# A change to a kernel

A Trainium2 kernel in Tile. Each change is traced through the code before it is run; then its result is given, and at the end why.

## The inputs

From the reference program:

~~~python
D_MODEL = 1024
BATCH = 1
SEQ = 512
DEPTH = 2
CTX_LEN = 256
GRID_W = 64
N_EVEN = (DEPTH + 1) // 2
N_ODD = DEPTH // 2
DEEPNORM_ALPHA = (2.0 * DEPTH) ** 0.25
DEEPNORM_BETA = (8.0 * DEPTH) ** -0.25
LN_EPS = 1e-5
RMS_EPS = 1e-6
N_MOD = 9
D_FF = 2816
MACARON_WEIGHT = 0.5
GDN_HEADS = 4
GDN_HEAD_DIM = 128
GDN_WIDTH = GDN_HEADS * GDN_HEAD_DIM
GDN_CONV = 5
GDN_CHUNK = 64
CONV_CH = D_MODEL // 2
CONV_WIDTH = 31
EVEN_SPLITS = (3 * GDN_WIDTH, 4 * GDN_WIDTH, 4 * GDN_WIDTH + 4 * GDN_HEADS)
EVEN_IN = 4 * GDN_WIDTH + 4 * GDN_HEADS + 2 * CONV_CH
EVEN_OUT = GDN_WIDTH + CONV_CH
ATT_HEADS = 8
ATT_KV_HEADS = 2
ATT_GROUP = ATT_HEADS // ATT_KV_HEADS
ATT_HEAD_DIM = 128
ATT_BLOCK = 128
ROPE_THETA = 10000.0
ODD_IN = (ATT_HEADS + 2 * ATT_KV_HEADS) * ATT_HEAD_DIM
ODD_OUT = ATT_HEADS * ATT_HEAD_DIM
kernel_name = "hybrid_gdn_conformer_gqa_dit_block"
~~~

The reference program's inputs, by name, type and shape:

~~~text
x: float32 [1, 512, 1024]
c: float32 [1, 1024]
ctx: float32 [1, 256, 1024]
c_ctx: float32 [1024]
ada_w: float32 [2, 1024, 9216]
ada_b: float32 [2, 9216]
ln_g: float32 [2, 3, 1024]
ln_b: float32 [2, 3, 1024]
ffn_w_gu: float32 [2, 2, 1024, 5632]
ffn_w_down: float32 [2, 2, 2816, 1024]
even_w_in: float32 [1, 1024, 3088]
even_qkv_conv: float32 [1, 5, 1536]
gdn_a_log: float32 [1, 2, 4]
gdn_dt_bias: float32 [1, 2, 4]
gdn_out_norm: float32 [1, 128]
cf_dw_conv: float32 [1, 31, 512]
cf_dw_bias: float32 [1, 512]
cf_ln_g: float32 [1, 512]
cf_ln_b: float32 [1, 512]
even_w_out: float32 [1, 1024, 1024]
attn_w_in: float32 [1, 1024, 1536]
attn_q_norm: float32 [1, 128]
attn_k_norm: float32 [1, 128]
attn_w_out: float32 [1, 1024, 1024]
~~~

## The kernel

This version passes the check below. Parts that the changes do not touch are left out, as marked.

~~~python
import contextlib
import heapq
import math
import numpy as np
import concourse.bass as bass
import concourse.bacc as bacc
import concourse.tile as tile
from concourse import mybir
F32 = mybir.dt.float32
F32R = mybir.dt.float32r
I32 = mybir.dt.int32
AF = mybir.ActivationFunctionType
ALU = mybir.AluOpType
PSUM = bass.MemoryType.PSUM
DRAM = bass.MemoryType.DRAM
class Tile:
    def __init__(self, name, shape, dt, pool, tag):
        self.name, self.shape, self.dt, self.pool, self.tag = name, list(shape), dt, pool, tag
        self.first = self.last = self.made = self.slot = None
        self.left = 0
        self.seen = []
class View:
    __slots__ = ("tile", "ap", "how")
    def __init__(self, tile, ap, how=()):
        self.tile, self.ap, self.how = tile, ap, how
    @property
    def shape(self):
        return self.ap.shape
    @property
    def dtype(self):
        return self.ap.dtype
    def __getitem__(self, i):
        return View(self.tile, self.ap[i], self.how + (("__getitem__", (i,), {}),))
    def _do(self, f, *a, **k):
        return View(self.tile, getattr(self.ap, f)(*a, **k), self.how + ((f, a, k),))
    def rearrange(self, *a, **k):
        return self._do("rearrange", *a, **k)
    def bitcast(self, *a):
        return self._do("bitcast", *a)
    def to_broadcast(self, *a):
        return self._do("to_broadcast", *a)
    def real(self):
        v = self.tile.made
        for f, a, k in self.how:
            v = getattr(v, f)(*a, **k)
        return v
# ... lines 47 to 72 left out
    def __init__(self, prog, name):
        self.prog, self.name = prog, name
    def __getattr__(self, f):
        return lambda *a, **k: self.prog.record(self.name, f, a, k)
SILU, EXP = 1, 2
SETS = {AF.Silu: SILU, AF.Exp: EXP, AF.Tanh: SILU | EXP}
def cols(v):
    return math.prod(v.shape[1:])
class Program:
    LAT = 0.2
    SAME = {"tensor": 0.0, "vector": 0.127, "scalar": 0.15, "gpsimd": 0.107, "sync": 0.2}
    WINDOW = 3.413
    def __init__(self, slots):
        self.dry = bacc.Bacc("TRN2", target_bir_lowering=False, num_devices=1)
        self.slots = slots
        self.ops, self.tiles, self.bias, self.labels = [], [], 0, []
        for e in ("tensor", "vector", "scalar", "gpsimd", "sync"):
            setattr(self, e, Engine(self, e))
    def tile(self, shape, dt, name, pool, tag=None):
        name = f"{name}_{len(self.tiles)}"
        t = Tile(name, shape, dt, pool, tag)
        self.tiles.append(t)
        return View(t, self.dry.dram_tensor(name, list(shape), dt).ap())
    @contextlib.contextmanager
    def rank(self, n):
        old, self.bias = self.bias, self.bias + n
        yield
        self.bias = old
# ... lines 101 to 164 left out
    def order(self, look=30.0, reserve=1, ahead=30.0):
        ops = self.ops
        N = len(ops)
# ... lines 168 to 207 left out
        def fits(o):
# ... lines 209 to 211 left out
            for t in o.tiles:
                if t.tag and t.slot is None:
                    if not free[t.tag] or free[t.tag][0][0] > now:
                        return False
                    if t.first != frontier and frontier < t.first:
                        m = occ[t.tag][frontier:t.first].max()
                        if m + (reserve if o.eng == "sync" and t.tag in ("p4",) else 0) >= self.slots[t.tag]:
                            return False
            return True
        while done < N:
            moved = False
            for e in engines:
                if idle[e] > now:
                    continue
                s, r = soon[e], ready[e]
                while s and s[0][0] <= now:
                    n = heapq.heappop(s)[1]
                    heapq.heappush(r, (ops[n].pri, n))
                pick, aside, other = None, [], None
                tries = 0
                while r and tries < 60:
                    c = heapq.heappop(r)
                    o = ops[c[1]]
                    tries += 1
                    if not fits(o):
                        aside.append(c)
                        continue
                    if e == "scalar" and o.set and table and not o.set & table:
                        if other is None:
                            other = c
                            continue
                        aside.append(c)
                        continue
                    pick = c
                    break
                if other is not None:
                    if pick is None or pick[0] > other[0] + 250:
                        if pick is not None:
                            aside.append(pick)
                        pick = other
                    else:
                        aside.append(other)
                for c in aside:
                    heapq.heappush(r, c)
                if pick is None:
                    continue
                o = ops[pick[1]]
                moved = True
                cost = o.cost
                if e == "scalar" and o.set:
                    if table and not o.set & table:
                        cost += 1.28
                        table = o.set
                    else:
                        table = o.set & table if table else o.set
                for t in o.tiles:
                    if t.tag and t.slot is None:
                        t.slot = heapq.heappop(free[t.tag])[1]
                        if frontier < t.first:
                            occ[t.tag][frontier:t.first] += 1
                if e == "tensor":
                    while now >= edge:
                        warm = busy > 0.75 * self.WINDOW or warm and busy > 0.33 * self.WINDOW
                        busy, edge = 0.0, edge + self.WINDOW
                    if not warm:
# ... lines 277 to 279 left out
                o.at = len(seq)
                seq.append(o)
                idle[e] = now + cost
                o.end = now + cost
# ... lines 284 to 287 left out
                for t in o.tiles:
                    t.left -= 1
                    end_of[t] = max(end_of.get(t, 0.0), o.end)
                    if t.left == 0 and t.tag:
                        heapq.heappush(free[t.tag], (end_of[t] + self.LAT, t.slot))
                        occ[t.tag][frontier:t.last + 1] -= 1
                for u in users[o.n]:
                    q = ops[u]
                    q.wait -= 1
                    q.est = max(q.est, o.end + (self.SAME[o.eng] if q.eng == o.eng else self.LAT + 0.08 * (q.eng == "tensor")))
                    if not q.wait:
                        heapq.heappush(soon[q.eng], (q.est, u))
                if e == "tensor":
                    for x in lines:
                        while x[2] < len(x[1]) and ops[x[1][x[2]]].start is not None:
                            x[2] += 1
                while frontier < N and ops[frontier].start is not None:
                    frontier += 1
            if not moved:
                nxt = [idle[e] for e in engines if idle[e] > now]
                nxt += [soon[e][0][0] for e in engines if soon[e] and soon[e][0][0] > now]
                nxt += [x[0] for v in free.values() for x in v if x[0] > now]
                if not nxt:
                    raise ValueError(f"stuck at {frontier} of {N}: {ops[frontier].lab} {ops[frontier].f}")
                now = min(nxt)
        self.time = max(o.end for o in ops)
        return seq
    def emit(self, tc, pools, seq):
        nc = tc.nc
        real = lambda v: v.real() if isinstance(v, View) else v
        self.names = {}
        with tc.manual_schedule():
            for o in seq:
                for t in o.tiles:
                    if t.made is None:
                        k = {"tag": f"{t.tag}{t.slot}", "bufs": 1} if t.tag else {}
                        t.made = pools[t.pool].tile(t.shape, t.dt, name=t.name, **k)
                f = getattr(getattr(nc, o.eng), o.f)
                i = f(*[real(x) for x in o.a], **{k: real(x) for k, x in o.k.items()})
                self.names[o.n] = i.ins.name
CTX, LAT = 256, 512
NT = CTX + LAT
FF = 2816
NF = FF // 128
ALPHA = 4.0 ** 0.25
MAGIC = 1597463007.0
BIG = 1e30
C_ = (0, CTX, 1)
L_ = (CTX, LAT, 0)
L1 = (CTX, 256, 0)
L2 = (CTX + 256, 256, 0)
class Feat:
    def __init__(self, net, K, dt=F32, ctx=True):
        page = lambda s: net.page(dt).rearrange("p (s n) -> p s n", s=s)
        self.C = [page(4) for _ in range(K // 4)] if ctx else None
        self.L = [page(2) for _ in range(K // 2)]
        self.K = K
    def groups(self, c0, n):
        if c0 < CTX:
            return [(4 * i, t[:, :, c0:c0 + n]) for i, t in enumerate(self.C)]
        return [(2 * i, t[:, :, c0 - CTX:c0 - CTX + n]) for i, t in enumerate(self.L)]
    def at(self, k, c0, n):
        t, s = (self.C, 4) if c0 < CTX else (self.L, 2)
        c0 -= 0 if c0 < CTX else CTX
        return t[k // s][:, k % s, c0:c0 + n]
    def pages(self):
        return (self.C or []) + self.L
class Net:
    SLOTS = {"b": 8, "p4": 46, "cA": 3, "cB": 3, "gate": 3, "nwt": 3, "lnS": 6, "gt": 5, "inv": 2, "ms": 8, "kv": 2, "qv": 4, "st": 4, "mx": 8}
    def __init__(self, io, out):
        self.nc, self.io, self.out = Program(self.SLOTS), io, out
    def bank(self):
        return self.nc.tile([128, 512], F32, "b", "psum", "b")
    def page(self, dt=F32):
        return self.nc.tile([128, 1024], dt, "p4", "work", "p4")
    def small(self, shape, tag):
        return self.nc.tile(shape, F32, tag, "work", tag)
    def const(self, shape, name, dt=F32):
        return self.nc.tile(shape, dt, name, "const")
    def dram(self, shape, name):
        return self.nc.tile(shape, F32, name, "dram")
    def mm3(self, ps, a, b, start, stop):
        mm = self.nc.tensor.matmul
        mm(ps, a[0], b[0], start=start, stop=False)
        mm(ps, a[0], b[1], start=False, stop=False)
        mm(ps, a[1], b[0], start=False, stop=stop)
    def halves(self, src, hi, lo):
        self.nc.scalar.activation(hi, src, AF.Copy)
        self.nc.vector.tensor_tensor(lo, src, hi.bitcast(F32), op=ALU.subtract)
    def weight(self, src, n=128):
        raw = self.page()
        self.nc.sync.dma_start(raw.rearrange("p (k n) -> p k n", n=n), src)
        hi, lo = self.page(F32R), self.page(F32R)
        self.halves(raw, hi, lo)
        return hi.rearrange("p (k n) -> p k n", n=n), lo.rearrange("p (k n) -> p k n", n=n)
    def rows_to_cols(self, dst, parts):
        nc = self.nc
        tot = sum(p.shape[0] for p in parts)
        raw = self.page()[0:tot, 0:128]
        o = 0
        for p in parts:
            nc.sync.dma_start(raw[o:o + p.shape[0], :], p)
            o += p.shape[0]
        ps = self.bank()
        nc.tensor.transpose(ps[:, 0:tot], raw, self.ident[0:tot, 0:tot])
        nc.vector.tensor_copy(dst, ps[:, 0:tot])
    def setup(self):
        nc = self.nc
        self.cond = self.const([128, 8, 32], "cond")
        craw = self.page()[0:16, 0:128]
        nc.sync.dma_start(craw[0:8, :], self.io["c"].rearrange("o (k p) -> (o k) p", p=128))
        nc.sync.dma_start(craw[8:16, :], self.io["c_ctx"].rearrange("(k p) -> k p", p=128))
        self.ident = self.const([128, 128], "ident")
        nc.gpsimd.memset(self.ident, 0.0)
        nc.gpsimd.affine_select(self.ident, self.ident, compare_op=ALU.not_equal, fill=1.0, base=0, pattern=[[-1, 128]], channel_multiplier=1)
        nc.gpsimd.memset(self.cond, 0.0)
        ps = self.bank()
        nc.tensor.transpose(ps[:, 0:16], craw, self.ident[0:16, 0:16])
        nc.scalar.activation(self.cond[:, :, 0:2], ps[:, 0:16].rearrange("p (m k) -> p k m", m=2), AF.Silu)
        self.ones32 = self.const([128, 32], "ones32")
        nc.vector.memset(self.ones32, 1.0)
        self.sel = {}
        for T in (2, 4):
            self.sel[T] = s = self.const([128, T, 128], f"sel{T}")
            nc.vector.memset(s, 0.0)
            for q in range(4):
                nc.vector.memset(s[32 * q:32 * q + 1, q % T, :], 1.0)
        self.mods = [self.const([128, 2, 72], f"mods{l}") for l in range(2)]
        self.xa = Feat(self, 8)
    def new_x(self):
        self.xh, self.xl = Feat(self, 8, F32R), Feat(self, 8, F32R)
    def x_pair(self, k, c0, n):
        return self.xh.at(k, c0, n), self.xl.at(k, c0, n)
    def params(self):
        io = self.io
        self.adab = self.const([128, 2, 72], "adab")
        for l in range(2):
            self.rows_to_cols(self.adab[:, l, :], [io["ada_b"][l].rearrange("(r p) -> r p", p=128)])
        self.lngb = self.const([128, 96], "lngb")
        self.rows_to_cols(self.lngb, [io["ln_g"].rearrange("a b (r p) -> (a b r) p", p=128),
                                      io["ln_b"].rearrange("a b (r p) -> (a b r) p", p=128)])
        self.lnag = self.const([128, 96], "lnag")
        self.nc.vector.tensor_scalar(self.lnag, self.lngb, ALPHA, None, op0=ALU.mult)
    def load_x(self, tiles):
        nc = self.nc
        for t in tiles:
            raw = self.page()
            src = self.io["ctx"][0, 128 * t:128 * t + 128, :] if t < 2 else self.io["x"][0, 128 * (t - 2):128 * (t - 1), :]
            nc.sync.dma_start(raw, src)
            for h in range(2):
                ps = self.bank()
                for k in range(4):
                    nc.tensor.transpose(ps[:, 128 * k:128 * k + 128], raw[:, 512 * h + 128 * k:512 * h + 128 * k + 128], self.ident)
                v = ps.rearrange("p (k n) -> p k n", n=128)
                for k, dst in self.xa.groups(128 * t, 128):
                    if k // 4 == h:
                        nc.scalar.activation(dst, v[:, k % 4:k % 4 + dst.shape[1], :], AF.Copy)
    def ada(self, l, blk):
        nc = self.nc
        c0 = 2048 * blk
        nt = min(4, (9216 - c0) // 512)
        ps = self.bank()
        w = self.io["ada_w"][l].rearrange("(k p) n -> k p n", p=128)
        for k in range(8):
            for e in range(0, nt, 2):
                raw = self.page()
                nc.sync.dma_start(raw, w[k, :, c0 + 512 * e:c0 + 512 * e + 1024])
                for c in (e, e + 1):
                    nc.tensor.matmul(ps[32 * c:32 * c + 32, :], self.cond[:, k, :], raw[:, 512 * (c - e):512 * (c - e) + 512],
                                     start=k == 0, stop=k == 7, skip_group_check=True)
            yield
        P = 32 * nt
        sb = self.page()
        nc.scalar.activation(sb[0:P, 0:512], ps[0:P, :], AF.Copy)
        pt = self.bank()
        for j in range(4):
            nc.tensor.transpose(pt[:, 128 * j:128 * j + P], sb[0:P, 128 * j:128 * j + 128], self.ident[0:P, 0:P])
        m, b = self.mods[l], self.adab[:, l, :]
        o = 16 * blk
        for j in range(4):
            nc.vector.tensor_tensor(
                m[:, :, o:o + 4 * nt].rearrange("p m (c j) -> p m c j", j=4)[:, :, :, j],
                pt[:, 128 * j:128 * j + P].rearrange("p (c r) -> p r c", r=32)[:, 0:2, :],
                b[:, o:o + 4 * nt].rearrange("p (c j) -> p c j", j=4)[:, None, :, j].to_broadcast([128, 2, nt]),
                op=ALU.add)
        yield
    def adas(self, *blks):
        for l, b in blks:
            yield from self.ada(l, b)
    def chunk(self, l, i):
        return self.mods[l][:, :, 8 * i:8 * i + 8]
    def coef(self, l, i, gb=None):
        nc = self.nc
        t, s = self.chunk(l, i), self.chunk(l, i + 1)
        A = self.small([128, 2, 8], "cA")
        nc.vector.tensor_scalar(A, s, 1.0, None, op0=ALU.add)
        if gb is None:
            return A, t
        B = self.small([128, 2, 8], "cB")
        g, b = gb
        nc.vector.tensor_tensor(B, A, b[:, None, :].to_broadcast([128, 2, 8]), op=ALU.mult)
        nc.vector.tensor_tensor(B, B, t, op=ALU.add)
        nc.vector.tensor_tensor(A, A, g[:, None, :].to_broadcast([128, 2, 8]), op=ALU.mult)
        return A, B
    def half_gate(self, l, i):
        g = self.small([128, 2, 8], "gate")
        self.nc.vector.tensor_scalar(g, self.chunk(l, i), 0.5, None, op0=ALU.mult)
        return g
    def ln_cols(self, l, i):
        o = (l * 3 + i) * 8
        return (self.lngb[:, o:o + 8], self.lngb[:, 48 + o:48 + o + 8],
                self.lnag[:, o:o + 8], self.lnag[:, 48 + o:48 + o + 8])
    def rsqrt(self, y, v):
        nc = self.nc
        p, n = v.shape[0], v.shape[1]
        u = self.small([128, 128], "nwt")[0:p, 0:n]
        nc.vector.tensor_scalar(y.bitcast(I32), v.bitcast(I32), -0.5, MAGIC, op0=ALU.mult, op1=ALU.add)
        nc.vector.tensor_scalar(v, v, -0.5, None, op0=ALU.mult)
        for _ in range(3):
            nc.vector.tensor_tensor(u, y, y, op=ALU.mult)
            nc.vector.tensor_tensor(u, u, v, op=ALU.mult)
            nc.vector.scalar_tensor_tensor(y, u, 1.5, y, op0=ALU.add, op1=ALU.mult)
    def spread(self, S, T):
        ps = self.bank()
        p = S.shape[0]
        for c in range(T):
            self.nc.tensor.matmul(ps[:, 128 * c:128 * c + 128], self.sel[T if p == 128 else 4][0:p, c, :], S, start=True, stop=True)
        return ps
    def normalize(self, groups, n, eps):
        nc = self.nc
        T = n // 128
        nk = sum(g.shape[1] for g in groups)
        inv = 1.0 / (128 * nk)
        def colsum(ps, src, k, R):
            for s in range(src.shape[1]):
                for c in range(T):
                    q = (k + s) % R * T + c
                    nc.tensor.matmul(ps[32 * q:32 * q + 32, 0:128], self.ones32, src[:, s, 128 * c:128 * c + 128],
                                     start=k + s < R, stop=k + s >= nk - R, skip_group_check=True)
            return k + src.shape[1]
        ps = self.bank()
        k = 0
        for g in groups:
            k = colsum(ps, g, k, 4 // T)
        S = self.small([128, 128], "lnS")
        nc.vector.tensor_scalar(S, ps[:, 0:128], inv, None, op0=ALU.mult)
        pm = self.spread(S, T)
        ps = self.bank()
        k = 0
        for g in groups:
            s = g.shape[1]
            nc.vector.tensor_tensor(g, g, pm[:, None, 0:n].to_broadcast([128, s, n]), op=ALU.subtract)
            sq = self.page()[:, 0:s * n].rearrange("p (s n) -> p s n", n=n)
            nc.scalar.activation(sq, g, AF.Square)
            k = colsum(ps, sq, k, 1)
        P = 32 * T
        V = self.small([128, 128], "lnS")
        R = self.small([128, 128], "lnS")
# ... lines 546 to 548 left out
        for g in groups:
            nc.vector.tensor_tensor(g, g, pr[:, None, 0:n].to_broadcast([128, g.shape[1], n]), op=ALU.mult)
    def normalize_x(self, c0, n):
        self.normalize([g for _, g in self.xa.groups(c0, n)], n, 1e-5)
    def modulate(self, c0, n, cond, A, B, ag, ab):
        nc = self.nc
        for (k, z), (_, h), (_, l) in zip(*(x.groups(c0, n) for x in (self.xa, self.xh, self.xl))):
            ns = z.shape[1]
            m = self.page()[:, 0:ns * n].rearrange("p (s n) -> p s n", n=n)
            for s in range(ns):
                a, b = A[:, cond, k + s:k + s + 1], B[:, cond, k + s:k + s + 1]
                (nc.gpsimd if s % 2 else nc.vector).tensor_scalar(m[:, s], z[:, s], a, b, op0=ALU.mult, op1=ALU.add)
                nc.scalar.activation(h[:, s], z[:, s], AF.Identity, scale=a, bias=b)
            nc.vector.tensor_tensor(l, m, h.bitcast(F32), op=ALU.subtract)
            if ag is None:
                nc.gpsimd.tensor_scalar(z, z, ALPHA, 0.0, op0=ALU.mult, op1=ALU.add)
            else:
                for s in range(ns):
                    nc.gpsimd.tensor_scalar(z[:, s], z[:, s], ag[:, k + s:k + s + 1], ab[:, k + s:k + s + 1], op0=ALU.mult, op1=ALU.add)
    def residual(self, ps, m, c0, n, gate, cond):
        x = self.xa.at(m, c0, n)
        self.nc.vector.scalar_tensor_tensor(x, ps[:, 0:n], gate[:, cond, m:m + 1], x, op0=ALU.mult, op1=ALU.add)
    def ffn(self, l, i, head, body, tail, gate, then, fill, first=None):
        nc = self.nc
        wgu = self.io["ffn_w_gu"][l, i].rearrange("(k p) n -> p k n", p=128)
        wd = self.io["ffn_w_down"][l, i].rearrange("(k p) n -> k p n", p=128)
        ctx = body[0][0] < CTX
        hid = {}
        def U(j):
            if j % 2 == 0:
                hid[j // 2] = Feat(self, 4, F32R, ctx)
            return [self.weight(wgu[:, :, o + 128 * j:o + 128 * j + 128]) for o in (0, FF)]
        def Dn(g):
            return [self.weight(wd[j][:, None, :], 1024) for j in (2 * g, 2 * g + 1)]
        def up(j, chs, w):
            h = hid[j // 2]
            for c0, n, cond in chs:
                pg, pu = self.bank(), self.bank()
                for (hi, lo), ps in zip(w, (pg, pu)):
                    for k in range(8):
                        self.mm3(ps[:, 0:n], (hi[:, k, :], lo[:, k, :]), self.x_pair(k, c0, n), k == 0, k == 7)
                sg = self.page()[:, 0:n]
                nc.scalar.activation(sg, pg[:, 0:n], AF.Silu)
                nc.vector.tensor_tensor(sg, sg, pu[:, 0:n], op=ALU.mult)
                self.halves(sg, h.at(2 * (j % 2), c0, n), h.at(2 * (j % 2) + 1, c0, n))
        def down(g, chs, w):
            h = hid[g]
            for c0, n, cond in chs:
                for m in range(8):
                    ps = self.bank()
                    for e in range(2):
                        self.mm3(ps[:, 0:n], tuple(x[:, 0, 128 * m:128 * m + 128] for x in w[e]),
                                 (h.at(2 * e, c0, n), h.at(2 * e + 1, c0, n)), e == 0, e == 1)
                    self.residual(ps, m, c0, n, gate, cond)
        G = NF // 2
        w0, w1 = U(0), U(1)
        for ch in head:
            up(0, [ch], w0)
            up(1, [ch], w1)
        if first:
            first()
        gate = self.half_gate(l, gate)
        for g in range(1, G):
            up(2 * g, body, U(2 * g))
            down(g - 1, body, Dn(g - 1))
            next(fill, None)
            next(fill, None)
            if g < G - 1:
                up(2 * g + 1, body, U(2 * g + 1))
                next(fill, None)
        for _ in fill:
            pass
        w = U(NF - 1)
        if then is None:
            d = self.last_weights(l, i, gate[:, 0, :])
            for ch in tail:
                up(NF - 1, [ch], w)
                for t in range((ch[0] - CTX) // 128, (ch[0] - CTX + ch[1]) // 128):
                    self.finish(d, hid[G - 1], t)
            return
        d = None
        for ch in tail:
            up(NF - 1, [ch], w)
            d = d or Dn(G - 1)
            for c in ([ch] if ch[1] == 256 else [(ch[0], 256, ch[2]), (ch[0] + 256, 256, ch[2])]):
                down(G - 1, [c], d)
                then(c)
R_CONV = 800
class Six:
    def __init__(self, net):
        self.pages = [net.page() for _ in range(3)]
    def __getitem__(self, t):
        return self.pages[t // 2][:, 512 * (t % 2):512 * (t % 2) + 512]
    def head(self, i, h):
        return self.pages[i].rearrange("p (t c) -> p t c", t=2)[:, :, 128 * h:128 * h + 128]
class Even:
    def even_params(self):
        nc, io = self.nc, self.io
        self.qw = self.const([128, 60], "qw")
        self.rows_to_cols(self.qw, [io["even_qkv_conv"][0].rearrange("j (i p) -> (j i) p", p=128)])
        self.dw = self.const([128, 124], "dw")
        self.rows_to_cols(self.dw, [io["cf_dw_conv"][0].rearrange("j (i p) -> (j i) p", p=128)])
        nc.vector.tensor_scalar(self.dw, self.dw, 0.5, None, op0=ALU.mult)
        self.cf = self.const([128, 13], "cf")
        self.rows_to_cols(self.cf, [io["cf_dw_bias"][0].rearrange("(i p) -> i p", p=128),
                                    io["cf_ln_g"][0].rearrange("(i p) -> i p", p=128),
                                    io["cf_ln_b"][0].rearrange("(i p) -> i p", p=128),
                                    io["gdn_out_norm"]])
        ab = self.const([128, 2, 8], "ab")
        nc.sync.dma_start(ab[:, 0, :], io["gdn_a_log"][0].rearrange("d h -> (d h)")[None, :].to_broadcast([128, 8]))
        nc.sync.dma_start(ab[:, 1, :], io["gdn_dt_bias"][0].rearrange("d h -> (d h)")[None, :].to_broadcast([128, 8]))
        nc.scalar.activation(ab[:, 0, :], ab[:, 0, :], AF.Exp)
        self.expa, self.dtb = ab[:, 0, :], ab[:, 1, :]
        self.cum = [self.const([128, 128], f"cum{d}") for d in range(2)]
        self.strict = [self.const([128, 128], f"strict{d}") for d in range(2)]
        self.incl = [self.const([128, 128], f"incl{d}") for d in range(2)]
        for d in range(2):
            s = 1 if d == 0 else -1
            for t, v, fill in ((self.cum[d], 1.0, 0.0), (self.incl[d], 0.0, -BIG)):
                nc.gpsimd.memset(t, v)
                nc.gpsimd.affine_select(t, t, pattern=[[s, 128]], compare_op=ALU.is_ge, fill=fill, base=0, channel_multiplier=-s)
            nc.gpsimd.memset(self.strict[d], 0.0)
            nc.gpsimd.affine_select(self.strict[d], self.strict[d], pattern=[[-s, 128]], compare_op=ALU.is_gt, fill=BIG, base=0, channel_multiplier=s)
        self.ones = self.const([128, 128], "ones")
        nc.vector.memset(self.ones, 1.0)
        self.same = self.const([128, 128], "same")
        nc.gpsimd.memset(self.same, 1.0)
        self.band(self.same.rearrange("p (b x) -> p b x", x=16), 16, 16, 0, 8)
        self.eye16 = self.const([128, 16, 16], "eye16")
        flat = self.eye16.rearrange("p r c -> p (r c)")
        nc.gpsimd.memset(flat, 0.0)
        nc.gpsimd.memset(flat[:, 0:256:17], 1.0)
        self.pair = {}
        for s in (16, 32):
            m = self.const([128, 128], f"pair{s}")
            nc.gpsimd.memset(m, 1.0)
            v = m.rearrange("p (b e x) -> p b e x", e=2, x=s)
            for e in range(2):
                self.band(v[:, :, e, :], 2 * s, s, s * (1 - e), 64 // s)
            self.pair[s] = m
    def band(self, v, pitch, size, off, nb):
        sel = self.nc.gpsimd.affine_select
        x = v.shape[2]
        sel(v, v, pattern=[[-pitch, nb], [0, x]], compare_op=ALU.is_ge, fill=0.0, base=-off, channel_multiplier=1)
        sel(v, v, pattern=[[pitch, nb], [0, x]], compare_op=ALU.is_ge, fill=0.0, base=off + size - 1, channel_multiplier=-1)
    def proj(self, c0):
        w = self.weight(self.io["even_w_in"][0].rearrange("(k p) n -> p k n", p=128)[:, :, c0:c0 + 128])
        bC, bL = self.bank(), self.bank()
        for ps, (o, n, _) in ((bC, C_), (bL, L_)):
            for k in range(8):
                self.mm3(ps[:, 0:n], (w[0][:, k, :], w[1][:, k, :]), self.x_pair(k, o, n), k == 0, k == 7)
        return bC, bL
    def gates(self):
        nc = self.nc
        bC, bL = self.proj(2048)
        sb = self.page()
        nc.scalar.activation(sb[0:16, 0:256], bC[0:16, 0:256], AF.Copy)
        nc.scalar.activation(sb[0:16, 256:768], bL[0:16, :], AF.Copy)
        pt = self.bank()
        for t in range(6):
            nc.tensor.transpose(pt[:, 16 * t:16 * t + 16], sb[0:16, 128 * t:128 * t + 128], self.ident[0:16, 0:16])
        pv = pt[:, 0:96].rearrange("p (t c) -> p t c", c=16)
        T = lambda name: self.const([128, 6, 8], name)
        self.beta = T("beta")
        g, x, u, s, r = (self.small([128, 6, 8], "gt") for _ in range(5))
        nc.vector.tensor_tensor(x, pv[:, :, 0:8], self.dtb[:, None, :].to_broadcast([128, 6, 8]), op=ALU.add)
        nc.vector.tensor_scalar(u, x, -1.0, None, op0=ALU.mult)
        nc.vector.tensor_tensor(u, u, x, op=ALU.min)
# ... lines 717 to 727 left out
        nc.vector.tensor_tensor(x, x, r, op=ALU.add)
        nc.vector.scalar_tensor_tensor(g, x, -1.0, self.expa[:, None, :].to_broadcast([128, 6, 8]), op0=ALU.mult, op1=ALU.mult)
        nc.scalar.activation(self.beta, pv[:, :, 8:16], AF.Exp, scale=-1.0)
        nc.vector.tensor_scalar(self.beta, self.beta, 1.0, None, op0=ALU.add)
# ... lines 732 to 735 left out
        for d in range(2):
            pd = pc[:, 64 + 24 * d:88 + 24 * d]
            nc.tensor.matmul(pd, self.cum[d], g[:, :, 4 * d:4 * d + 4], start=True, stop=True)
            nc.vector.tensor_copy(self.gc[:, :, 4 * d:4 * d + 4], pd.rearrange("p (t h) -> p t h", h=4))
        nc.tensor.matmul(pc[:, 0:48], self.ones, g.rearrange("p t c -> p (t c)"), start=True, stop=True)
        nc.vector.tensor_scalar(self.ngc, self.gc, -1.0, None, op0=ALU.mult)
        self.egl, self.etail, self.ebg = T("egl"), T("etail"), T("ebg")
# ... lines 743 to 757 left out
        x, acc = self.page(), self.page()
# ... lines 759 to 801 left out
    def conv31(self, i):
        nc = self.nc
        x, acc = self.gin[i], self.page()
        a = acc[:, 0:783]
        nc.vector.tensor_scalar(a, x[:, 0:783], self.dw[:, i:i + 1], None, op0=ALU.mult)
        for j in range(1, 31):
            nc.vector.scalar_tensor_tensor(a, x[:, j:j + 783], self.dw[:, 4 * j + i:4 * j + i + 1], a, op0=ALU.mult, op1=ALU.add)
        b = self.cf[:, i:i + 1]
        nc.scalar.activation(x[:, 0:256], acc[:, 0:256], AF.Identity, bias=b)
        nc.scalar.activation(x[:, 256:768], acc[:, 271:783], AF.Identity, bias=b)
    def conformer(self):
        nc = self.nc
        self.ch, self.cl = Feat(self, 4, F32R), Feat(self, 4, F32R)
        for c0, n, _ in (C_, L_):
            self.normalize([x[:, None, c0:c0 + n] for x in self.gin], n, 1e-5)
            for i in range(4):
                x = self.gin[i][:, c0:c0 + n]
                nc.scalar.activation(x, x, AF.Silu, scale=self.cf[:, 4 + i:5 + i], bias=self.cf[:, 8 + i:9 + i])
                self.halves(x, self.ch.at(i, c0, n), self.cl.at(i, c0, n))
    def zgate(self, h):
        nc = self.nc
        bC, bL = self.proj(1536 + 128 * h)
        v = self.page()[:, 0:NT]
        nc.scalar.activation(v[:, 0:CTX], bC[:, 0:CTX], AF.Silu)
        nc.scalar.activation(v[:, CTX:NT], bL, AF.Silu)
        nc.gpsimd.tensor_scalar(v, v, self.cf[:, 12:13], 0.0, op0=ALU.mult, op1=ALU.add)
        nc.sync.dma_start(self.z[h], v)
    def token_major(self, src, dst, scale=None):
        nc = self.nc
        for t in range(6):
            ps = self.bank()
            for h in range(4):
                nc.tensor.transpose(self.hs(ps, h), self.hs(src[t], h), self.ident)
            if scale is None:
                nc.scalar.activation(dst[t], ps, AF.Copy)
            else:
                nc.vector.tensor_tensor(self.by_head(dst[t]), self.by_head(ps), self.over(scale[:, t, :]), op=ALU.mult)
    def feature_major(self, src, dst):
        nc = self.nc
        for t in range(6):
            ps = self.bank()
            for h in range(4):
                nc.tensor.transpose(self.hs(ps, h), self.hs(src[t], h), self.ident)
            nc.scalar.activation(dst[t], ps, AF.Copy)
    def hs(self, ap, h):
        return ap[:, 128 * h:128 * h + 128]
    def by_head(self, ap):
        return ap.rearrange("p (h n) -> p h n", h=4)
    def over(self, v):
        return v[:, :, None].to_broadcast([128, 4, 128])
    def each(self, m):
        return m[:, None, :].to_broadcast([128, 4, 128])
    def row(self, t, d):
        p = self.page()
        r0 = 8 * t + 4 * d
        self.nc.sync.dma_start(p[:, 0:512], self.gcd[r0:r0 + 4, :].rearrange("r x -> (r x)")[None, :].to_broadcast([128, 512]))
        return p
    def make_m(self, t, d, M):
        nc = self.nc
        p = self.row(t, d)
        E = p[:, 512:1024]
        nc.gpsimd.tensor_tensor(self.by_head(E), self.by_head(p[:, 0:512]), self.each(self.strict[d]), op=ALU.add)
        k = self.kT[t]
        ps = self.bank()
# ... lines 866 to 872 left out
    def solve16(self, M, d, n, res):
        nc = self.nc
        m = 4 * n
        P = 8 * m
# ... lines 877 to 884 left out
        A = pg[0:P, 0:256].rearrange("p (r c) -> p r c", c=16)
# ... lines 886 to 888 left out
        X = pg[0:P, 256:512].rearrange("p (r c) -> p r c", c=16)
        U = pg[0:P, 512:768].rearrange("p (r c) -> p r c", c=16)
        T = pg[0:P, 768:1024].rearrange("p (r c) -> p r c", c=16)
# ... lines 892 to 911 left out
    def spread16(self, v, dst):
        self.nc.gpsimd.tensor_tensor(dst.rearrange("p (h b c) -> p h b c", h=4, c=16),
                                     v[:, :, None, :].to_broadcast([128, 4, 8, 16]),
                                     self.same.rearrange("p (b c) -> p b c", c=16)[:, None, :, :].to_broadcast([128, 4, 8, 16]), op=ALU.mult)
# ... lines 916 to 929 left out
    def level(self, G, s):
        nc = self.nc
        U, X, Y, C = G["U"], G["X"], G["Y"], G["C"][s]
        py = self.bank()
# ... lines 934 to 944 left out
    def last_level(self, G):
        nc = self.nc
        t, d = G["id"]
        M, U, X, Y = G["M"], G["U"], G["X"], G["Y"]
        lo, hi = slice(0, 64), slice(64, 128)
        a, b = (lo, hi) if d == 0 else (hi, lo)
        sub = lambda v, h, p, c: v[p, 128 * h + c.start:128 * h + c.stop]
        kb = self.page()[:, 0:512]
        nc.gpsimd.tensor_tensor(self.by_head(kb), self.by_head(self.kt[t]), self.over(self.ebg[:, t, 4 * d:4 * d + 4]), op=ALU.mult)
        py = self.bank()
# ... lines 955 to 969 left out
        raw, ET = p[:, 0:512], p[:, 512:1024]
        nc.gpsimd.tensor_tensor(self.by_head(ET), self.by_head(raw), self.each(self.incl[d]), op=ALU.add)
        G["at"], G["qe"], G["vb"], G["kt"] = (x[:, 512 * e:512 * e + 512] for x in (self.page(), self.page()) for e in range(2))
        k, q = self.kT[t], self.qT[t]
        ps = self.bank()
# ... lines 975 to 984 left out
    def step(self, G, first, last):
        nc = self.nc
        t, d = G["id"]
        S = self.S[d]
# ... lines 989 to 1018 left out
    def merge(self, t):
# ... lines 1020 to 1029 left out
        ps = self.bank()
# ... lines 1031 to 1035 left out
        nc.vector.tensor_tensor(m, ps, z, op=ALU.mult)
        for (k, h), (_, l) in zip(self.oh.groups(128 * t, 128), self.ol.groups(128 * t, 128)):
            self.halves(self.by_head(m)[:, k:k + h.shape[1]], h, l)
    def out_part(self, w, halves, ch, gate):
        c0, n, cond = ch
        for m in range(8):
            ps = self.bank()
            for k in range(4):
                self.mm3(ps[:, 0:n], tuple(x[:, 0, 128 * m:128 * m + 128] for x in w[k]),
                         tuple(x.at(k, c0, n) for x in halves), k == 0, k == 3)
            self.residual(ps, m, c0, n, gate, cond)
    def even(self, tail, then, fill):
# ... lines 1048 to 1063 left out
        def make(r, d):
            a, b = self.page(), self.page()
            M = [a[:, 0:512], a[:, 512:1024], b[:, 0:512]]
            ids = order[r][3 * d:3 * d + 3]
            for m, g in zip(M, ids):
                groups[g] = {"id": g, "M": m}
                self.make_m(*g, m)
            inv = self.solve16((a, M[2]), d, 3, b[:, 512:896])
            for n, g in enumerate(ids):
                groups[g]["inv"] = [x[:, n] for x in inv]
# ... lines 1074 to 1096 left out
        S = self.page()
# ... lines 1098 to 1100 left out
        for n, g in enumerate(seq):
            G = groups[g]
# ... lines 1103 to 1109 left out
        for _ in fill:
            pass
        gate = self.chunk(0, 5)
# ... lines 1113 to 1127 left out
    def pages_of(self, p):
        return p.rearrange("p s n -> p (s n)")
def rope_tables():
    n = 32
    inv = np.float32(10000.0) ** (-np.arange(n, dtype=np.float32) / np.float32(n))
    pos = np.arange(LAT)
    row, col = (pos // 64).astype(np.float32), (pos % 64).astype(np.float32)
    ang = np.concatenate([row[:, None] * inv, col[:, None] * inv], axis=-1).astype(np.float32)
    return np.stack([np.cos(ang), np.sin(ang)]).astype(np.float32)
R_OUT = 400
class Odd:
    def odd_params(self):
        nc, io = self.nc, self.io
# ... lines 1141 to 1169 left out
    def squares(self, ps, v):
        sq = self.page()
        for h in range(2):
            self.nc.scalar.activation(sq[:, 128 * h:128 * h + 128], ps[:, 128 * h:128 * h + 128], AF.Square, accum_out=v[:, h:h + 1])
    def rms(self, v, r):
        self.nc.vector.tensor_scalar(v, v, 1.0 / 128, 1e-6, op0=ALU.mult, op1=ALU.add)
        self.rsqrt(r, v)
    def tok_weights(self, cb):
        w = self.io["attn_w_in"][0].rearrange("(k p) n -> p k n", p=128)
        return [self.weight(w[:, k:k + 4, 256 * cb:256 * cb + 256], 256) for k in (0, 4)]
    def tok_proj(self, w, t):
        ps = self.bank()
        for k in range(8):
            hi, lo = w[k // 4]
            self.mm3(ps[:, 0:256], self.x_pair(k, 128 * t, 128), (hi[:, k % 4, :], lo[:, k % 4, :]), k == 0, k == 7)
        return ps
    def keys(self):
# ... lines 1187 to 1189 left out
        K = []
# ... lines 1191 to 1232 left out
    def head(self, g, h, q, dst):
# ... lines 1234 to 1236 left out
        P = []
        for t in range(4):
            lhs = tuple(x[:, 128 * t:128 * t + 128] for x in (qh, ql))
            pC, pL = self.bank(), self.bank()
            self.mm3(pC[:, 0:256], lhs, (kh[:, 0:256], kl[:, 0:256]), True, True)
            self.mm3(pL, lhs, (kh[:, 256:768], kl[:, 256:768]), True, True)
            m = self.small([128, 4], "mx")
            nc.vector.tensor_reduce(m[:, 0:1], pC[:, 0:256], axis=mybir.AxisListType.X, op=ALU.max)
            nc.vector.tensor_reduce(m[:, 1:2], pL, axis=mybir.AxisListType.X, op=ALU.max)
# ... lines 1246 to 1253 left out
            nc.gpsimd.tensor_scalar(p, p, m[:, 2:3], 0.0, op0=ALU.mult, op1=ALU.add)
            P.append(p)
        po = self.bank()
        for c in range(6):
            pt = self.bank()
            for t in range(4):
                nc.tensor.transpose(pt[:, 128 * t:128 * t + 128], P[t][:, 128 * c:128 * c + 128], self.ident)
            T = self.page(F32R)
            self.halves(pt, T[:, 0:512], T[:, 512:1024])
            self.mm3(po, (self.v[c][:, 128 * g:128 * g + 128], self.v[c][:, 256 + 128 * g:384 + 128 * g]),
                     (T[:, 0:512], T[:, 512:1024]), c == 0, c == 5)
        self.halves(po, dst[0].at(h, CTX, LAT), dst[1].at(h, CTX, LAT))
    def odd(self, tail, then, fill):
        nc = self.nc
        self.odd_params()
        self.kT = [[self.page(F32R)[:, 0:NT] for _ in range(2)] for _ in range(2)]
        v = [self.page(F32R) for _ in range(3)]
        self.v = [v[t // 2][:, 512 * (t % 2):512 * (t % 2) + 512] for t in range(6)]
        self.keys()
        gate = self.chunk(1, 5)
        wo = self.io["attn_w_out"][0].rearrange("(k p) n -> k p n", p=128)
        dst = [(Feat(self, 4, F32R, False), Feat(self, 4, F32R, False)) for _ in range(2)]
        out = lambda g: [self.weight(wo[k][:, None, :], 1024) for k in range(4 * g, 4 * g + 4)]
        Q = self.queries(0)
        for c in range(4):
            if c < 3:
                Q += self.queries(c + 1)
            for h in (2 * c, 2 * c + 1):
                self.head(h // 4, h % 4, Q[h], dst[h // 4])
            if c == 1:
                with nc.rank(R_OUT):
                    self.out_part(out(0), dst[0], L_, gate)
        for _ in fill:
            pass
        w = out(1)
        self.new_x()
        for ch in tail:
            self.out_part(w, dst[1], ch, gate)
            then(ch)
class Final:
    def rows(self, cols):
        nc = self.nc
        ps = self.bank()
        nc.tensor.transpose(ps[0:8, 0:128], cols, self.ident)
        sb = self.page()[0:8, 0:128]
        nc.vector.tensor_copy(sb, ps[0:8, 0:128])
        d = self.dram([8, 128], "row")
        nc.sync.dma_start(d, sb)
        r = self.page()
        nc.sync.dma_start(r, d.rearrange("r x -> (r x)")[None, :].to_broadcast([128, 1024]))
        return r
    def param_row(self, v):
        r = self.page()
        self.nc.sync.dma_start(r, v[None, :].to_broadcast([128, 1024]))
        return r
    def last_weights(self, l, i, gate):
        nc = self.nc
        g = self.rows(gate)
        self.lnrow = [self.param_row(self.io[n][l, 2]) for n in ("ln_g", "ln_b")]
        w = []
        for j in (NF - 2, NF - 1):
            raw = self.page()
            nc.sync.dma_start(raw, self.io["ffn_w_down"][l, i, 128 * j:128 * j + 128, :])
            nc.gpsimd.tensor_tensor(raw, raw, g, op=ALU.mult)
            p = self.page(F32R), self.page(F32R)
            self.halves(raw, *p)
            w.append(p)
        return w
    def finish(self, w, h, t):
        nc = self.nc
        c0 = CTX + 128 * t
        x = self.page()
        st = self.small([128, 8], "st")
        for e in range(2):
            ps = self.bank()
            for k in range(4):
                nc.tensor.matmul(ps[:, 128 * k:128 * k + 128], self.xa.at(4 * e + k, c0, 128), self.ident, start=k == 0, stop=False)
            for j in range(2):
                c = slice(512 * e, 512 * e + 512)
                self.mm3(ps, (h.at(2 * j, c0, 128), h.at(2 * j + 1, c0, 128)), (w[j][0][:, c], w[j][1][:, c]), False, j == 1)
            nc.scalar.activation(x[:, c], ps, AF.Copy, accum_out=st[:, e:e + 1])
        nc.vector.tensor_tensor(st[:, 2:3], st[:, 0:1], st[:, 1:2], op=ALU.add)
        nc.vector.tensor_scalar(st[:, 2:3], st[:, 2:3], -1.0 / 1024, None, op0=ALU.mult)
        sq = self.page()
        nc.scalar.activation(sq, x, AF.Square, bias=st[:, 2:3], accum_out=st[:, 3:4])
        nc.vector.tensor_scalar(st[:, 4:5], st[:, 3:4], 1.0 / 1024, 1e-5, op0=ALU.mult, op1=ALU.add)
        self.rsqrt(st[:, 5:6], st[:, 4:5])
        y = self.page()
        g, b = self.lnrow
        for e in range(2):
            c = slice(512 * e, 512 * e + 512)
            nc.vector.tensor_scalar(x[:, c], x[:, c], st[:, 2:3], st[:, 5:6], op0=ALU.add, op1=ALU.mult)
            nc.vector.tensor_tensor(y[:, c], x[:, c], g[:, c], op=ALU.mult)
            nc.vector.tensor_tensor(y[:, c], y[:, c], b[:, c], op=ALU.add)
            nc.sync.dma_start(self.out[0, 128 * t:128 * t + 128, c], y[:, c])
import numpy as np
from contextlib import ExitStack
R_START = 250
class Kernel(Even, Odd, Final, Net):
    def sub(self, l, i, mod):
        g, b, ag, ab = self.ln_cols(l, i)
        AB = []
        def then(ch):
            if not AB:
                AB.extend(self.coef(mod[0], mod[1], (g, b)))
            c0, n, cond = ch
            self.normalize_x(c0, n)
            self.modulate(c0, n, cond, AB[0], AB[1], ag, ab)
        return then
    def run(self):
        every = [C_, L_]
        split = [C_, L1, L2]
        drain = lambda *b: [None for _ in self.adas(*b)]
        self.setup()
        self.params()
        drain((0, 0))
        self.load_x((0, 1))
        A, B = self.coef(0, 0)
        self.new_x()
        self.modulate(0, CTX, 1, A, B, None, None)
        with self.nc.rank(R_START):
            self.load_x((2, 3, 4, 5))
            for c0, n, cond in (L1, L2):
                self.modulate(c0, n, cond, A, B, None, None)
        self.ffn(0, 0, split, every, every, 2, self.sub(0, 0, (0, 3)), self.adas((0, 2), (0, 3), (0, 4)),
                 lambda: drain((0, 1)))
        self.even_params()
        self.even(split, self.sub(0, 1, (0, 6)), iter(()))
        self.ffn(0, 1, split, every, every, 8, self.sub(0, 2, (1, 0)), self.adas((1, 0), (1, 1)))
        self.ffn(1, 0, split, every, every, 2, self.sub(1, 0, (1, 3)), self.adas((1, 2), (1, 3), (1, 4)))
        self.odd([L1, L2], self.sub(1, 1, (1, 6)), iter(()))
        self.ffn(1, 1, [L1, L2], [L_], [L1, L2], 8, None, iter(()))
    def emit(self, tc, ctx):
        pools = {"const": ctx.enter_context(tc.tile_pool(name="const", bufs=1)),
                 "work": ctx.enter_context(tc.tile_pool(name="work", bufs=1)),
                 "dram": ctx.enter_context(tc.tile_pool(name="scratch", bufs=1, space=DRAM)),
                 "psum": ctx.enter_context(tc.tile_pool(name="psum", bufs=1, space=PSUM))}
        self.nc.emit(tc, pools, self.nc.order())
_INS = ["x", "c", "ctx", "c_ctx", "ada_w", "ada_b", "ln_g", "ln_b", "ffn_w_gu", "ffn_w_down",
        "even_w_in", "even_qkv_conv", "gdn_a_log", "gdn_dt_bias", "gdn_out_norm",
        "cf_dw_conv", "cf_dw_bias", "cf_ln_g", "cf_ln_b", "even_w_out",
        "attn_w_in", "attn_q_norm", "attn_k_norm", "attn_w_out"]
def kernel(**inputs):
    import concourse.bacc as bacc
    from concourse.bass_utils import run_bass_kernel_spmd
    nc = bacc.Bacc("TRN2", target_bir_lowering=False, num_devices=1)
    arrays = {f"in_{n}_dram": np.ascontiguousarray(inputs[n]) for n in _INS}
    arrays["in_rope_dram"] = rope_tables()
    io = {k[3:-5]: nc.dram_tensor(k, a.shape, mybir.dt.from_np(a.dtype), kind="ExternalInput").ap() for k, a in arrays.items()}
    out = nc.dram_tensor("out_0_dram", (1, LAT, 1024), F32, kind="ExternalOutput").ap()
    with tile.TileContext(nc) as tc, ExitStack() as ctx:
        k = Kernel(io, out)
        k.run()
        k.emit(tc, ctx)
    r = run_bass_kernel_spmd(nc, [arrays], core_ids=[0])
    return r.results[0]["out_0_dram"]
~~~

## The check

Each version is built for the chip and then run in the instruction-level simulator with its race detector on. The run must end, and the outputs must be finite and agree with the reference within bounds. A version can fail by a data race, a semaphore race, a deadlock, NaN or inf, wrong values, a read of memory that it has not written, or a refusal by the build. The simulator fills memory that was never written with NaN and refuses most reads of bytes that still belong to an earlier tile. Tile gives a tile its slot at its first write; tiles of one tag take their slots in the order in which the code first writes them, while other ready work may be reordered; a deadlock over slots is found when the kernel is built.

## Change 1, to the kernel above

~~~diff
--- before.py
+++ after.py
@@ -336,6 +336,7 @@
 L_ = (CTX, LAT, 0)
 L1 = (CTX, 256, 0)
 L2 = (CTX + 256, 256, 0)
+R_ADA = 100
 class Feat:
     def __init__(self, net, K, dt=F32, ctx=True):
         page = lambda s: net.page(dt).rearrange("p (s n) -> p s n", s=s)
@@ -471,27 +472,63 @@
                 b[:, o:o + 4 * nt].rearrange("p (c j) -> p c j", j=4)[:, None, :, j].to_broadcast([128, 2, nt]),
                 op=ALU.add)
         yield
-    def adas(self, *blks):
-        for l, b in blks:
-            yield from self.ada(l, b)
+    def ada_sum(self, l, i, conds=2):
+        nc = self.nc
+        w = self.io["ada_w"][l].rearrange("(k p) n -> k p n", p=128)
+        acc = []
+        for k in range(8):
+            raw = self.page()
+            nc.sync.dma_start(raw, w[k, :, 1024 * i:1024 * i + 1024])
+            for m in range(conds):
+                c = self.cond[:, k, m:m + 1]
+                if k == 0:
+                    acc.append(self.page())
+                    nc.vector.tensor_scalar(acc[m], raw, c, None, op0=ALU.mult)
+                else:
+                    nc.vector.scalar_tensor_tensor(acc[m], raw, c, acc[m], op0=ALU.mult, op1=ALU.add)
+            yield
+        ps = self.bank()
+        for e in range(2):
+            for m in range(conds):
+                q = conds * e + m
+                nc.tensor.matmul(ps[32 * q:32 * q + 32, :], self.ones32, acc[m][:, 512 * e:512 * e + 512], start=True, stop=True, skip_group_check=True)
+        P = 64 * conds
+        sb = self.page()
+        nc.scalar.activation(sb[0:P, 0:512], ps[0:P, :], AF.Copy)
+        pt = self.bank()
+        for j in range(4):
+            nc.tensor.transpose(pt[:, 128 * j:128 * j + P], sb[0:P, 128 * j:128 * j + 128], self.ident[0:P, 0:P])
+        for e in range(2):
+            for m in range(conds):
+                q = conds * e + m
+                o = 8 * i + 4 * e
+                nc.vector.tensor_tensor(self.mods[l][:, m, o:o + 4], pt.rearrange("p (j x) -> p x j", x=128)[:, 32 * q, :], self.adab[:, l, o:o + 4], op=ALU.add)
+        yield
+    def ada_sums(self, l, *mods):
+        for i in mods:
+            yield from self.ada_sum(l, i, self.conds(l, i))
+    def conds(self, l, i):
+        return 1 if l == 1 and i > 4 else 2
     def chunk(self, l, i):
         return self.mods[l][:, :, 8 * i:8 * i + 8]
     def coef(self, l, i, gb=None):
         nc = self.nc
-        t, s = self.chunk(l, i), self.chunk(l, i + 1)
-        A = self.small([128, 2, 8], "cA")
+        n = self.conds(l, i)
+        t, s = (self.chunk(l, j)[:, 0:n] for j in (i, i + 1))
+        A = self.small([128, 2, 8], "cA")[:, 0:n]
         nc.vector.tensor_scalar(A, s, 1.0, None, op0=ALU.add)
         if gb is None:
             return A, t
-        B = self.small([128, 2, 8], "cB")
-        g, b = gb
-        nc.vector.tensor_tensor(B, A, b[:, None, :].to_broadcast([128, 2, 8]), op=ALU.mult)
+        B = self.small([128, 2, 8], "cB")[:, 0:n]
+        g, b = (v[:, None, :].to_broadcast([128, n, 8]) for v in gb)
+        nc.vector.tensor_tensor(B, A, b, op=ALU.mult)
         nc.vector.tensor_tensor(B, B, t, op=ALU.add)
-        nc.vector.tensor_tensor(A, A, g[:, None, :].to_broadcast([128, 2, 8]), op=ALU.mult)
+        nc.vector.tensor_tensor(A, A, g, op=ALU.mult)
         return A, B
     def half_gate(self, l, i):
-        g = self.small([128, 2, 8], "gate")
-        self.nc.vector.tensor_scalar(g, self.chunk(l, i), 0.5, None, op0=ALU.mult)
+        n = self.conds(l, i)
+        g = self.small([128, 2, 8], "gate")[:, 0:n]
+        self.nc.vector.tensor_scalar(g, self.chunk(l, i)[:, 0:n], 0.5, None, op0=ALU.mult)
         return g
     def ln_cols(self, l, i):
         o = (l * 3 + i) * 8
@@ -600,6 +637,10 @@
                         self.mm3(ps[:, 0:n], tuple(x[:, 0, 128 * m:128 * m + 128] for x in w[e]),
                                  (h.at(2 * e, c0, n), h.at(2 * e + 1, c0, n)), e == 0, e == 1)
                     self.residual(ps, m, c0, n, gate, cond)
+        def extra(n):
+            with nc.rank(R_ADA):
+                for _ in range(n):
+                    next(fill, None)
         G = NF // 2
         w0, w1 = U(0), U(1)
         for ch in head:
@@ -610,12 +651,12 @@
         gate = self.half_gate(l, gate)
         for g in range(1, G):
             up(2 * g, body, U(2 * g))
+            extra(2)
             down(g - 1, body, Dn(g - 1))
-            next(fill, None)
-            next(fill, None)
+            extra(2)
             if g < G - 1:
                 up(2 * g + 1, body, U(2 * g + 1))
-                next(fill, None)
+                extra(2)
         for _ in fill:
             pass
         w = U(NF - 1)
@@ -1363,10 +1404,10 @@
     def run(self):
         every = [C_, L_]
         split = [C_, L1, L2]
-        drain = lambda *b: [None for _ in self.adas(*b)]
+        drain = lambda *b: [None for _ in self.ada(*b)]
         self.setup()
         self.params()
-        drain((0, 0))
+        drain(0, 0)
         self.load_x((0, 1))
         A, B = self.coef(0, 0)
         self.new_x()
@@ -1375,12 +1416,12 @@
             self.load_x((2, 3, 4, 5))
             for c0, n, cond in (L1, L2):
                 self.modulate(c0, n, cond, A, B, None, None)
-        self.ffn(0, 0, split, every, every, 2, self.sub(0, 0, (0, 3)), self.adas((0, 2), (0, 3), (0, 4)),
-                 lambda: drain((0, 1)))
+        self.ffn(0, 0, split, every, every, 2, self.sub(0, 0, (0, 3)), self.ada_sums(0, 4, 5, 6, 7, 8),
+                 lambda: drain(0, 1))
         self.even_params()
         self.even(split, self.sub(0, 1, (0, 6)), iter(()))
-        self.ffn(0, 1, split, every, every, 8, self.sub(0, 2, (1, 0)), self.adas((1, 0), (1, 1)))
-        self.ffn(1, 0, split, every, every, 2, self.sub(1, 0, (1, 3)), self.adas((1, 2), (1, 3), (1, 4)))
+        self.ffn(0, 1, split, every, every, 8, self.sub(0, 2, (1, 0)), self.ada_sums(1, 0, 1, 2))
+        self.ffn(1, 0, split, every, every, 2, self.sub(1, 0, (1, 3)), self.ada_sums(1, 3, 4, 5, 6, 7, 8))
         self.odd([L1, L2], self.sub(1, 1, (1, 6)), iter(()))
         self.ffn(1, 1, [L1, L2], [L_], [L1, L2], 8, None, iter(()))
     def emit(self, tc, ctx):
~~~

### Trace

1. Hunks in order.
   - `R_ADA = 100`, a module constant.
   - `adas` goes. `ada_sum`, `ada_sums` and `conds` come in. They touch tag `p4` (raw, `acc`, `sb`), tag `b` (`ps`, `pt`), and consts `cond`, `ones32`, `ident`, `adab`, `mods`.
   - `coef` and `half_gate` slice tags `cA`, `cB`, `gate` and `mods` to `0:n`.
   - `ffn` gets `extra(n)` under `nc.rank(R_ADA)`, called three times a trip.
   - `run` sets `drain` to one `ada` block and passes new fills. No explicit semaphore appears.

2. Names. `adas` was called from `run` in two forms, and both are replaced: `drain(0, 0)` reaches `self.ada(0, 0)`, and the fills use `ada_sums`. `even` is partly left out, but `even` and `odd` are each handed `iter(())` as the fill. In `extra`, `nc` is the local `nc = self.nc` of `ffn` and `fill` its parameter. `rank` restores `self.bias` after its yield, and `next(fill, None)` raises nothing at exhaustion.

3. Coverage of `mods`: is every chunk still produced before its reader? `ada(l, blk)` covers 2048 columns, so blk 0 writes chunks 0 and 1 and blk 1 writes 2 and 3. Layer 0 therefore has 0 to 3 from `ada` and 4 to 8 from `ada_sums(0, 4, 5, 6, 7, 8)`. Its readers:
   - `coef(0, 0)` reads 0, 1, after `drain(0, 0)`.
   - `half_gate(0, 2)` follows `first()`, which is `drain(0, 1)`.
   - `sub(0, 0, (0, 3))` reads 3, 4 in the tail, after `for _ in fill`.
   - `chunk(0, 5)`, `coef(0, 6)` and gate 8 come later still.

   Layer 1 gets 0, 1, 2 in `ffn(0, 1)`. Its tail reads 0, 1 through `(1, 0)`, and the next call reads gate 2. Chunks 3 to 8 are filled in `ffn(1, 0)`, whose tail reads 3, 4; 5 to 8 are read afterwards. Every chunk has a writer earlier in program order.

4. Trips. G is 11. For g = 1..9, `extra` runs 6 steps; g = 10 runs 4, for 58 in all. One `ada_sum` yields 8 + 1 = 9 times, so the fills need 45, 27 and 54. All fit, and `for _ in fill: pass` would take any remainder.

5. Arithmetic of `ada_sum`. `raw` holds rows 128k..128k+127 and columns 1024i..1024i+1023; for i = 8 that ends at 9216, the width. `c = self.cond[:, k, m:m + 1]` is the fp32 [128,1] scalar for those rows.
   - At k = 0, `tensor_scalar(acc[m], raw, c, None, op0=ALU.mult)` writes all 1024 columns, so the new page is not read first.
   - At k = 1 (`scalar_tensor_tensor(acc[m], raw, c, acc[m], ...)`) the result is raw·c + acc; k = 4 and k = 7 repeat it.

   Here `acc` holds per-partition partials, and `ones32.T @ acc` sums over the 128 partitions. That is the same total as the old accumulation over k. Only columns 0 and 1 of `cond` are used, the two that Silu wrote; m = 0 is `c` (latent, cond 0) and m = 1 is `c_ctx`.

6. PSUM placement. With conds = 2, q = 2e + m gives 0..3, so output partitions start at 0, 32, 64, 96. With conds = 1, q is 0 or 1. Each output is [32, 512] fp32, which is 2048 bytes, one bank. Could the second `start=True` in the bank wipe the first result? The Trainium skill's PSUM page says `first_mm` clears bits, not data, over bank × written quadrants; these quadrants are disjoint and each group is a single matmul. Closed on both counts. The shape, fp32 operands and 32-aligned column positions satisfy the 512-column limit and the tile position rule.

7. Is anything unwritten copied? P = 64·conds. Conds = 2 writes four quadrants and P = 128; conds = 1 writes two and P = 64. `ones32` has 32 columns, so every row of each quadrant is written. `sb[0:P, 0:512]` is then complete.

8. The strided read. The transpose puts `sb[row, 128j + p]` at `pt[p, 128j + row]`. `pt.rearrange("p (j x) -> p x j", x=128)[:, 32 * q, :]` gives column 128j + 32q for j = 0..3, shape [128,4].
   - For i = 4, e = 1, m = 0, conds = 2: q = 2, and the values belong to columns 512 + 128j + p of chunk 4, feature block 4 + j. They land at o = 36, so 36 + j = 8·4 + 4 + j. Right.
   - With conds = 1 the largest offset is 32, inside the 64 written columns.

   The add has one PSUM input (`pt`) and one SBUF input (`adab`), both fp32, and writes SBUF. That is legal on VectorE. `adab[:, l, o:o + 4]` matches [128,4].

9. Question: does anyone read the condition 1 half of layer 1 chunks 5 to 8, now never written? Readers:
   - `odd` takes `chunk(1, 5)` whole, but as a view; `residual` reads `gate[:, cond, m:m + 1]`, and both calls use `L_`, `L1`, `L2`, with cond 0.
   - `coef(1, 6)` has n = 1 by `conds`, so A, B and t, s are [128,1,8], and the broadcast is `[128, n, 8]`. `sub(1, 1, (1, 6))` runs on L1, L2, indexing `A[:, 0, ...]`.
   - `half_gate(1, 8)` takes n = 1. `down` uses cond 0 through body `[L_]`, and `last_weights` takes `gate[:, 0, :]`.
   - `coef(1, 3)` serves C_, and `conds` returns 2 for 3 and 4.

   No operand spans the unwritten half.

10. Slots of `p4`: the new pages `acc` live across 8 yields, inside the FFN trips. Layout count: xa 2 + 4 = 6, xh and xl 12, two `hid` groups of 3 each, one live weight set 4 plus a raw 1, `sg` 1, which is 30. Two `acc`, one raw or `sb` make about 33 of 46. In program order that fits. `fits` lets an op run ahead only if `occ` between frontier and its first use stays under `self.slots`, though parts of `fits` and `order` are left out.

11. Can `rank(100)` starve the frontier op into "stuck"? Positive bias presumably delays its priority by 100 places (`record` is left out). The heap is searched with `tries < 60`, so 60 unplaceable ready ops on one engine ahead of it would be needed; a window of about 100 ops spread over several engines makes that remote. Tag `b` eases: the old block held `ps` across eight yields, the new one takes `ps` and `pt` within one step.

12. Ordering. `acc` is written and read on the vector queue in a chain, then read by PE. All such hazards pass through `record` and Tile's own dependency tracking; nothing in the diff bypasses them. The VectorE inputs `raw`, `acc` and `c` all start at partition 0, so the quadrant hang rule does not apply.

13. Weighing: no certain fault was found. The riskiest new access is the strided `pt` read together with the half-written layer 1 chunks; it closes at `return 1 if l == 1 and i > 4 else 2`, matched by the cond 0 tails. The remaining risk lies in the unseen scheduler lines, a slot stall. The forecast is a pass.

Verdict before the run: it passes the check (chance of passing: 89 in 100).

### Result

The version passed the check.

## Why change 1 passed

A near version read memory that it had not written, or went out of bounds:

~~~text
RuntimeError: Attempt to read data for sbuf tensor mods1_8_11868 (id: 979) accessed memory that's partially uninitialized
~~~

From that version to this one:

~~~diff
--- before.py
+++ after.py
@@ -507,23 +507,27 @@
     def ada_sums(self, l, *mods):
         for i in mods:
-            yield from self.ada_sum(l, i, 1 if l == 1 and i > 4 else 2)
+            yield from self.ada_sum(l, i, self.conds(l, i))
+    def conds(self, l, i):
+        return 1 if l == 1 and i > 4 else 2
     def chunk(self, l, i):
         return self.mods[l][:, :, 8 * i:8 * i + 8]
     def coef(self, l, i, gb=None):
         nc = self.nc
-        t, s = self.chunk(l, i), self.chunk(l, i + 1)
-        A = self.small([128, 2, 8], "cA")
+        n = self.conds(l, i)
+        t, s = (self.chunk(l, j)[:, 0:n] for j in (i, i + 1))
+        A = self.small([128, 2, 8], "cA")[:, 0:n]
         nc.vector.tensor_scalar(A, s, 1.0, None, op0=ALU.add)
         if gb is None:
             return A, t
-        B = self.small([128, 2, 8], "cB")
-        g, b = gb
-        nc.vector.tensor_tensor(B, A, b[:, None, :].to_broadcast([128, 2, 8]), op=ALU.mult)
+        B = self.small([128, 2, 8], "cB")[:, 0:n]
+        g, b = (v[:, None, :].to_broadcast([128, n, 8]) for v in gb)
+        nc.vector.tensor_tensor(B, A, b, op=ALU.mult)
         nc.vector.tensor_tensor(B, B, t, op=ALU.add)
-        nc.vector.tensor_tensor(A, A, g[:, None, :].to_broadcast([128, 2, 8]), op=ALU.mult)
+        nc.vector.tensor_tensor(A, A, g, op=ALU.mult)
         return A, B
     def half_gate(self, l, i):
-        g = self.small([128, 2, 8], "gate")
-        self.nc.vector.tensor_scalar(g, self.chunk(l, i), 0.5, None, op0=ALU.mult)
+        n = self.conds(l, i)
+        g = self.small([128, 2, 8], "gate")[:, 0:n]
+        self.nc.vector.tensor_scalar(g, self.chunk(l, i)[:, 0:n], 0.5, None, op0=ALU.mult)
         return g
     def ln_cols(self, l, i):
~~~

The weakest place is the half of `mods[1]` that is no longer written. For layer 1 and chunks 5 to 8, `conds` returns 1, so `ada_sum` writes only `self.mods[l][:, m, o:o + 4]` with m = 0. Each later reader of those chunks must stay on condition 0. `coef` slices `self.chunk(l, j)[:, 0:n]` and `half_gate` slices `self.chunk(l, i)[:, 0:n]`, with n from the same `conds`. `odd` passes `chunk(1, 5)` whole, but `residual` reads `gate[:, cond, m:m + 1]` and both visible `out_part` calls use cond 0.

The near version already wrote one condition, through `1 if l == 1 and i > 4 else 2`, while `coef` and `half_gate` still took both conditions of a chunk. Its run stopped on `mods1_8_11868` "partially uninitialized": `mods1` is the layer 1 tile. The message names no instruction; the reader is likely `coef(1, 6)`, first in program order, with `half_gate(1, 8)` open to the same fault.

The deciding rule is the check's: bytes never written may as a rule not be read by VectorE operands such as those in `coef` and `half_gate`. In the kernel before the change, `ada` wrote both conditions (`m[:, :, o:o + 4 * nt]`), so full-width reads were safe.

The trace in hindsight. The forecast was right. Step 9 decided it: it listed the readers of the unwritten half and closed `coef`, `half_gate`, `residual` and `last_weights` with lines. Step 1 is false in "called three times a trip": at g = 10 the guard `if g < G - 1` leaves two calls. Step 4 has it right, and 9·6 + 4 = 58 against 45, 27 and 54 recounts. Step 10's 30 and 33 pages recount too. Step 11 rests on a guess about `record` ("presumably"), and steps 10 to 12 on the left-out parts of `fits`, `order` and `record`. The pass settles the doubt about a slot stall, which would have shown when the kernel was built; behaviour on a chip is not run.

To carry over. When a change stops writing part of a tile, list every later reader of that tile and check that its slice is narrowed by the same condition, including readers that take the full width and use only part of the result.
